# Differential attention without softmax division: unnormalised weights and row sums carried into the head norm's statistic

A Trainium2 kernel in raw Bass, reviewed for correctness before it was run.

## The reference

~~~python
import math
import jax, jax.numpy as jnp
from jax import lax
import numpy as np
D_MODEL = 1024
BATCH = 1
SEQ = 512
DEPTH = 2
MEM_LEN = 256
N_MIXERS = 2
N_A = (DEPTH + N_MIXERS - 1) // N_MIXERS
N_B = DEPTH // N_MIXERS
ROPE_THETA = 10000.0
NORM_EPS = 1e-6
DA_HEADS = D_MODEL // 128
DA_QK_DIM = 64
DA_V_DIM = 2 * DA_QK_DIM
DA_Q_BLOCK = 128
DB_PAIRS = ((128, 1), (512, 4), (2048, 16))
DB_SLOTS = 8
DB_HEAD_DIM = 128
DB_Q_BLOCK = 64
XA_HEADS = 4
XA_HEAD_DIM = D_MODEL // XA_HEADS
D_FF = 4 * D_MODEL
kernel_name = 'hybrid_diff_dilated_encoder'
def rms_norm(x, g):
    xf = x.astype(jnp.float32)
    y = xf * lax.rsqrt(jnp.mean(xf * xf, axis=-1, keepdims=True) + NORM_EPS)
    return (y * g.astype(jnp.float32)).astype(x.dtype)
def rope(t, positions):
    dh = t.shape[-1]
    inv = ROPE_THETA ** (-jnp.arange(0, dh, 2, dtype=jnp.float32) / dh)
    ang = positions.astype(jnp.float32)[..., None] * inv
    ang = ang.reshape(ang.shape[:2] + (1,) * (t.ndim - 3) + (dh // 2,))
    cos, sin = jnp.cos(ang), jnp.sin(ang)
    tf = t.astype(jnp.float32)
    t1, t2 = tf[..., : dh // 2], tf[..., dh // 2:]
    return jnp.concatenate([t1 * cos - t2 * sin, t1 * sin + t2 * cos], axis=-1).astype(t.dtype)
def diff_attention(h, positions, w_qkv, lam, subln_g, w_o, lambda_init):
    B, S, _ = h.shape
    H, dq, dv = DA_HEADS, DA_QK_DIM, DA_V_DIM
    qkv = h @ w_qkv
    q, k, v = jnp.split(qkv, [H * 2 * dq, 2 * H * 2 * dq], axis=-1)
    q = rope(q.reshape(B, S, H, 2, dq), positions)
    k = rope(k.reshape(B, S, H, 2, dq), positions)
    v = v.reshape(B, S, H, dv)
    lamf = lam.astype(jnp.float32)
    lam_full = jnp.exp(jnp.sum(lamf[0] * lamf[1])) - jnp.exp(jnp.sum(lamf[2] * lamf[3])) + lambda_init
    nblk = S // DA_Q_BLOCK
    qb = q.reshape(B, nblk, DA_Q_BLOCK, H, 2, dq).transpose(1, 0, 2, 3, 4, 5)
    scale = dq ** -0.5
    def block(qi):
        s = jnp.einsum('bqhcd,bkhcd->bhcqk', qi, k).astype(jnp.float32) * scale
        p = jax.nn.softmax(s, axis=-1)
        a = (p[:, :, 0] - lam_full * p[:, :, 1]).astype(v.dtype)
        return jnp.einsum('bhqk,bkhd->bqhd', a, v)
    o = lax.map(block, qb)
    o = o.transpose(1, 0, 2, 3, 4).reshape(B, S, H, dv)
    o = rms_norm(o, subln_g) * (1.0 - lambda_init)
    return o.reshape(B, S, H * dv) @ w_o
def banded_attention(q, k, v, radius):
    N, L, H, Dh = q.shape
    QB = DB_Q_BLOCK
    nb = -(-L // QB)
    Lp = nb * QB
    KB = QB + 2 * radius
    q = jnp.pad(q, ((0, 0), (0, Lp - L), (0, 0), (0, 0)))
    kpad = ((0, 0), (radius, Lp - L + radius), (0, 0), (0, 0))
    k = jnp.pad(k, kpad)
    v = jnp.pad(v, kpad)
    idx = (jnp.arange(nb) * QB)[:, None] + jnp.arange(KB)[None, :]
    kb = k[:, idx]
    vb = v[:, idx]
    qb = q.reshape(N, nb, QB, H, Dh)
    rel = jnp.arange(KB)[None, :] - radius - jnp.arange(QB)[:, None]
    key_pos = idx - radius
    mask = (jnp.abs(rel) <= radius)[None] & ((key_pos >= 0) & (key_pos < L))[:, None, :]
    s = jnp.einsum('nbqhd,nbkhd->nbhqk', qb, kb).astype(jnp.float32) * (Dh ** -0.5)
    s = jnp.where(mask[None, :, None], s, -jnp.inf)
    m = jnp.max(s, axis=-1, keepdims=True)
    p = jnp.exp(s - m)
    den = jnp.sum(p, axis=-1, keepdims=True)
    o = jnp.einsum('nbhqk,nbkhd->nbqhd', (p / den).astype(v.dtype), vb)
    lse = (m + jnp.log(den))[..., 0]
    o = o.reshape(N, Lp, H, Dh)[:, :L]
    lse = lse.transpose(0, 1, 3, 2).reshape(N, Lp, H)[:, :L]
    return o, lse
def dilated_group(q, k, v, dilation, radius):
    B, S, H, Dh = q.shape
    L = S // dilation
    def split(t):
        return t.reshape(B, L, dilation, H, Dh).transpose(0, 2, 1, 3, 4).reshape(B * dilation, L, H, Dh)
    o, lse = banded_attention(split(q), split(k), split(v), radius)
    o = o.reshape(B, dilation, L, H, Dh).transpose(0, 2, 1, 3, 4).reshape(B, S, H, Dh)
    lse = lse.reshape(B, dilation, L, H).transpose(0, 2, 1, 3).reshape(B, S, H)
    return o, lse
def dilated_attention(h, positions, w_qkv, w_o):
    B, S, _ = h.shape
    G, H, Dh = len(DB_PAIRS), DB_SLOTS, DB_HEAD_DIM
    qkv = (h @ w_qkv).reshape(B, S, 3, G, H, Dh)
    q = rope(qkv[:, :, 0], positions)
    k = rope(qkv[:, :, 1], positions)
    v = qkv[:, :, 2]
    outs, lses = [], []
    for g, (window, dil) in enumerate(DB_PAIRS):
        o, lse = dilated_group(q[:, :, g], k[:, :, g], v[:, :, g], dil, (window // 2) // dil)
        outs.append(o)
        lses.append(lse)
    wts = jax.nn.softmax(jnp.stack(lses), axis=0)
    o = jnp.einsum('gbsh,gbshd->bshd', wts, jnp.stack(outs).astype(jnp.float32)).astype(h.dtype)
    return o.reshape(B, S, H * Dh) @ w_o
def memory_cross_attention(h, mem, mem_g, wq, wkv, wo):
    B, S, _ = h.shape
    H, Dh = XA_HEADS, XA_HEAD_DIM
    M = mem.shape[1]
    mn = rms_norm(mem, mem_g)
    q = (h @ wq).reshape(B, S, H, Dh)
    kv = (mn @ wkv).reshape(B, M, 2, H, Dh)
    s = jnp.einsum('bqhd,bkhd->bhqk', q, kv[:, :, 0]).astype(jnp.float32) * (Dh ** -0.5)
    p = jax.nn.softmax(s, axis=-1).astype(h.dtype)
    o = jnp.einsum('bhqk,bkhd->bqhd', p, kv[:, :, 1])
    return o.reshape(B, S, H * Dh) @ wo
def squared_relu_mlp(h, w_up, w_down):
    return jnp.square(jax.nn.relu(h @ w_up)) @ w_down
def setup_inputs(seed: int = 0) -> dict:
    key = jax.random.key(seed)
    ks = jax.random.split(key, 24)
    def gain(k, shape):
        return 1.0 + 0.05 * jax.random.normal(k, shape, jnp.float32)
    def weight(k, shape, fan_in):
        return jax.random.normal(k, shape, jnp.float32) * (fan_in ** -0.5)
    D = D_MODEL
    da_w = DA_HEADS * DA_V_DIM
    db_w = len(DB_PAIRS) * DB_SLOTS * DB_HEAD_DIM
    xa_w = XA_HEADS * XA_HEAD_DIM
    x = jax.random.normal(ks[0], (BATCH, SEQ, D), jnp.float32)
    mem = jax.random.normal(ks[1], (BATCH, MEM_LEN, D), jnp.float32)
    positions = (jnp.arange(SEQ, dtype=jnp.int32)[None, :]
                 + jax.random.randint(ks[2], (BATCH, 1), 0, 1024, dtype=jnp.int32))
    return {
        'x': x,
        'mem': mem,
        'positions': positions,
        'mix_pre_g': gain(ks[3], (DEPTH, D)),
        'mix_post_g': gain(ks[4], (DEPTH, D)),
        'da_w_qkv': weight(ks[5], (N_A, D, 3 * da_w), D),
        'da_lambda': 0.1 * jax.random.normal(ks[6], (N_A, 4, DA_QK_DIM), jnp.float32),
        'da_subln_g': gain(ks[7], (N_A, DA_V_DIM)),
        'da_w_o': weight(ks[8], (N_A, da_w, D), da_w),
        'db_w_qkv': weight(ks[9], (N_B, D, 3 * db_w), D),
        'db_w_o': weight(ks[10], (N_B, DB_SLOTS * DB_HEAD_DIM, D), DB_SLOTS * DB_HEAD_DIM),
        'xa_pre_g': gain(ks[11], (DEPTH, D)),
        'mem_g': gain(ks[12], (DEPTH, D)),
        'xa_wq': weight(ks[13], (DEPTH, D, xa_w), D),
        'xa_wkv': weight(ks[14], (DEPTH, D, 2 * xa_w), D),
        'xa_wo': weight(ks[15], (DEPTH, xa_w, D), xa_w),
        'xa_post_g': gain(ks[16], (DEPTH, D)),
        'ffn_pre_g': gain(ks[17], (DEPTH, D)),
        'w_up': weight(ks[18], (DEPTH, D, D_FF), D),
        'w_down': weight(ks[19], (DEPTH, D_FF, D), D_FF),
        'ffn_post_g': gain(ks[20], (DEPTH, D)),
    }
def reference(x, mem, positions, mix_pre_g, mix_post_g, da_w_qkv, da_lambda, da_subln_g, da_w_o,
              db_w_qkv, db_w_o, xa_pre_g, mem_g, xa_wq, xa_wkv, xa_wo, xa_post_g,
              ffn_pre_g, w_up, w_down, ffn_post_g):
    for i in range(DEPTH):
        j = i // N_MIXERS
        h = rms_norm(x, mix_pre_g[i])
        if i % N_MIXERS == 0:
            lambda_init = 0.8 - 0.6 * math.exp(-0.3 * i)
            mix = diff_attention(h, positions, da_w_qkv[j], da_lambda[j], da_subln_g[j], da_w_o[j], lambda_init)
        else:
            mix = dilated_attention(h, positions, db_w_qkv[j], db_w_o[j])
        x = x + rms_norm(mix, mix_post_g[i])
        h = rms_norm(x, xa_pre_g[i])
        x = x + rms_norm(memory_cross_attention(h, mem, mem_g[i], xa_wq[i], xa_wkv[i], xa_wo[i]), xa_post_g[i])
        h = rms_norm(x, ffn_pre_g[i])
        x = x + rms_norm(squared_relu_mlp(h, w_up[i], w_down[i]), ffn_post_g[i])
    return x
_drawn_inputs = setup_inputs
def setup_inputs(seed=0):
    import zlib
    import numpy as np
    out = dict(_drawn_inputs(seed))
    spreads = {}
    factors = {}
    for name, (base, spread) in spreads.items():
        noise = np.random.default_rng([zlib.crc32(name.encode()), seed]).standard_normal(out[name].shape)
        drawn = base * np.exp(spread * noise) if base else spread * noise
        out[name] = __import__('jax').numpy.asarray(drawn.astype(out[name].dtype))
    for name, factor in factors.items():
        out[name] = (out[name] * factor).astype(out[name].dtype)
    return out
~~~

## The kernel before

This version passed the check below.

Parts that the change does not touch are left out, as marked.

~~~python
import math
from contextlib import ExitStack
import numpy as np
import concourse.bass as bass
from concourse import mybir
D = 1024
S = 512
MEM = 256
P = 128
KT = D // P
NB = 512
EPS = 1e-6
THETA = 10000.0
DA_HEADS, DA_DQ = 8, 64
LAMBDA_INIT = 0.8 - 0.6 * math.exp(-0.3 * 0)
GROUPS, DB_DH = 3, 128
HALF = 4
DIL = 4
RADIUS = 64
XA_HEADS, XA_DH = 4, 256
XB = XA_DH // P
FF = 4 * D
CHUNKS = FF // D
MASKED = -1.0e37
LAYER_GAINS = ["mix_pre_g", "mix_post_g", "xa_pre_g", "mem_g", "xa_post_g", "ffn_pre_g", "ffn_post_g"]
# ... lines 26 to 48 left out
UNITS, TOTAL_UNITS = numbered(
    ["qkv0", "o0", "kv0", "xq0", "xo0", "ff0", "qkv1a", "qkv1b", "o1", "kv1", "xq1", "xo1", "ff1"],
    [6, 2, 4, 2, 2, 2 * CHUNKS + 2, 3 * GROUPS, 3 * GROUPS, 2, 4, 2, 2, 2 * CHUNKS + 2])
SPLIT_NAMES = ["pre0", "o0", "mem0", "xpre0", "xo0", "fpre0", "ff0", "pre1", "o1", "mem1", "xpre1", "xo1",
               "fpre1", "ff1"]
SPLITS, _ = numbered(SPLIT_NAMES, [KT * CHUNKS if n.startswith("ff") else KT for n in SPLIT_NAMES])
STAGED_NAMES = [n for n in SPLIT_NAMES if n[:2] in ("me", "ff")]
STAGED, _ = numbered(STAGED_NAMES, [KT * CHUNKS if n.startswith("ff") else KT for n in STAGED_NAMES])
STAT_NAMES = ["pre0", "mem0", "mix0", "xpre0", "xa0", "fpre0", "ff0",
              "pre1", "mix1", "xpre1", "xa1", "fpre1", "ff1"]
STATS, _ = numbered(STAT_NAMES, [1] * len(STAT_NAMES))
STAT_BEFORE = {"pre0": UNITS["qkv0"] + 1, "mem0": UNITS["o0"], "ff0": UNITS["qkv1a"], "pre1": UNITS["qkv1a"] + 1, "ff1": TOTAL_UNITS}
# ... lines 61 to 63 left out
PLAN = [(None, None), (None, None), (0, None), (1, None), (None, 0), (2, None), (None, 1), (3, None), (None, 2),
        (4, None), (None, 3), (5, None), (None, 4), (6, None), (None, 5), (7, None),
        (None, 6), (None, 7), (None, 8)]
FIRST_PLANNED = PLAN.index((0, None))
X_LOADS = [(0, 1), (1, 2)] + [(k, k + 2) for k in range(2, KT, 2)]
FIRST_PAIRS = {0: (0,), 2: (1,), 3: (2,), 4: (3,)}
BOUNDARIES = {"xa0": 0, "ff0": 1, "xa1": 2, "ff1": 3}
HALVED = (0, 1, 2)
HALVES = (slice(0, S // 2), slice(S // 2, S))
FRONT, BACK = HALVES
COLUMN_TILE = 32
WARM_MATMULS = 12
FRONT_PAIRS = {1: 1, 3: 2, 6: 3}
LATE_TILES = range(KT // 2, KT)
PRODUCTS = 7
QUARTER = P * HALF
MIXED_UNITS = 2 * (CHUNKS - 1)
P_A11, P_T2, P_T1, P_T3, P_A21, P_T4, P_A22 = range(PRODUCTS)
BANK_OF = (0, 1, 2, 3, 0, 3, 2)
SUMS, FIRSTS, JOINS = 4, 2, 4
SUM_OF = {P_T2: 2, P_T1: 1, P_T3: 4, P_A22: 3}
FOLDED = 7
NEVER = 9
UPPER, LOWER = slice(0, HALF), slice(HALF, KT)
INPUT_QUARTERS = ((UPPER, FRONT), (LOWER, FRONT), (LOWER, BACK))
SUM_QUARTERS = ((UPPER, FRONT), (UPPER, BACK), (LOWER, BACK), (LOWER, FRONT))
A11, A21, A22 = range(3)
LINE_PAD = 176
LATE_RESTS = ((), (2, 3), (4, 5), ())
REGION = 9 * KT * 256
T1, T3, T2, T4 = range(4)
SUMMED_BY_DVE = {"xpre0": 7, "fpre0": 6, "pre1": 6, "xpre1": 7, "fpre1": 6}
POOLED = {n: SUMMED_BY_DVE.get(n, 4 if n[:2] in ("xa", "ff") else 1 if n == "pre0" else KT) for n in STAT_NAMES}
# ... lines 97 to 111 left out
def build(nc, x, mem, positions, gains, consts, lam, subln_g, da_w_qkv, da_w_o, db_w_qkv, db_w_o,
          xa_wq, xa_wkv, xa_wo, w_up, w_down, out):
    f32, f32r, bf16, i32 = mybir.dt.float32, mybir.dt.float32r, mybir.dt.bfloat16, mybir.dt.int32
    ACT = mybir.ActivationFunctionType
    ALU = mybir.AluOpType
    AX = mybir.AxisListType
    def tiles(w):
        return w.rearrange("(r a p) (n c) -> r n p a c", a=2, p=P, c=NB)
    with ExitStack() as ctx:
        def sb(name, shape, dt=f32, scope=ctx):
            return scope.enter_context(nc.sbuf_tensor(name, shape, dt))
        def sem(name):
            return ctx.enter_context(nc.semaphore(name))
# ... lines 125 to 142 left out
            q1 = sb("q1", [P, GROUPS, HALF, S], scope=scope)
            k1 = sb("k1", [P, GROUPS, HALF, S], scope=scope)
            v1 = sb("v1", [P, GROUPS, S // P, HALF * P], scope=scope)
        with ExitStack() as scope:
            xq = sb("xq", [P, KT, S], scope=scope)
            xk = sb("xk", [P, KT, MEM], scope=scope)
            xv = sb("xv", [P, MEM // P, D], scope=scope)
            sb("mem_pad", [P, LINE_PAD], scope=scope)
            mem_hi = sb("mem_hi", [P, KT, MEM], f32r, scope=scope)
            mem_lo = sb("mem_lo", [P, KT, MEM], f32r, scope=scope)
            mem_sb = sb("mem_sb", [P, KT, MEM], scope=scope)
            mem_sq = sb("mem_sq", [P, KT, MEM], scope=scope)
        with ExitStack() as scope:
            ff_hi = sb("ff_hi", [P, KT, S], f32r, scope=scope)
            ff_lo = sb("ff_lo", [P, KT, S], f32r, scope=scope)
            sb("t_pad", [P, LINE_PAD], scope=scope)
            with ExitStack() as inner:
                angles_sb = sb("angles_sb", [P, 4, S], scope=inner)
            t_hi = sb("t_hi", [P, 4, HALF, S // 2], f32r, scope=scope)
            t_lo = sb("t_lo", [P, 4, HALF, S // 2], f32r, scope=scope)
        sb("region", [P, REGION])
        cos_sb = sb("cos_sb", [P, 1, S])
        sin_sb = sb("sin_sb", [P, 1, S])
        posf = sb("posf", [P, S])
        mask = sb("mask", [P, DIL, S], bf16)
        stage = sb("stage", [P, 2, S])
        half = sb("half", [P, 2, S])
        rstd = sb("rstd", [P, S])
        gain = sb("gain", [P, 2 * len(LAYER_GAINS), KT])
        cst = sb("cst", [P, 4])
        lam_sb = half[:, 1, 0:4 * DA_DQ].rearrange("p (a b) -> p a b", a=4)
        lam_w = sb("lam_w", [P, 8])
        subg = sb("subg", [P, 2])
        ones = sb("ones", [P, P])
        ident = sb("ident", [P, P])
        phase4 = sb("phase4", [P, DIL])
        eps = sb("eps", [P, 1])
        rstd_mem = sb("rstd_mem", [P, MEM])
        rstd_cols = sb("rstd_cols", [P, 2 * DIL])
        small = sb("small", [P, 2, 8])
        with ExitStack() as scope:
            e_sb = sb("e_sb", [P, 3, 1024], scope=scope)
            pT_sb = sb("pT_sb", [P, 2, S], scope=scope)
        with ExitStack() as scope:
            el_sb = sb("el_sb", [P, 3, S], scope=scope)
            near_sb = sb("near_sb", [P, 2, 2 * P], scope=scope)
            far_sb = sb("far_sb", [P, 2, 2, S], scope=scope)
        with ExitStack() as scope:
            ex_sb = sb("ex_sb", [P, 4, MEM], scope=scope)
            pxT_sb = sb("pxT_sb", [P, 2, MEM], scope=scope)
        sq = sb("sq", [P, KT, S])
        ps = ctx.enter_context(nc.psum_tensor("ps", [P, 8, NB], f32))
# ... lines 195 to 282 left out
        class Attention:
            def __init__(self, name, heads, blocks, dilated=False, narrow=False, first_bank=0):
                self.heads, self.steps, self.blocks = heads, S // P, blocks
                self.first_bank, self.turned_bank = first_bank, 4 - first_bank
# ... lines 287 to 306 left out
            def score_bank(self, t):
                return self.first_bank + 2 * (t % 2)
            def out_bank(self, h):
                return self.turned_bank + 2 + h % 2
            def narrow_scores(self, t):
# ... lines 312 to 563 left out
        def _(act):
# ... lines 565 to 587 left out
            def hidden_squares(b, layer, ii=0):
# ... lines 589 to 596 left out
                act.wait_ge(lo_ready, ii * KT + (split + n))
                nc.scalar.activation(stage_row, hidden_sb, ACT.Square).then_inc(staged, 2)
                act.wait_ge(staged, ii * KT + (first + n + 2))
                nc.scalar.activation(ff_hi[:, m:m + 2, :], stage[:, :, :], ACT.Copy).then_inc(hi_ready, 2)
            def mixed_block(b, layer, ii=0, next_unit=None, follows=True):
                bank = ps[:, 4 * (b % 2), 0:S // 2]
                n = first_tile(b)
                for i in range(PRODUCTS):
                    if i in (P_A11, P_A21):
                        act.wait_ge(product_done, of_block(b, PRODUCTS, i + 1, ii))
                    if i == P_A11:
                        if b > 0:
                            act.wait_ge(product_joined, of_block(b - 1, JOINS, 1, ii))
                        nc.scalar.activation(first_sb, bank, ACT.Copy).then_inc(first_read, 1)
                    if i == P_A21:
                        act.wait_ge(staged, ii * KT + (STAGED[f"ff{layer}"] + n))
                        nc.scalar.activation(hidden_sb[:, 0:S // 2], bank, ACT.Relu).then_inc(first_read, 1)
                    if next_unit is None:
                        mixed_head(b + 1, i, ii)
# ... lines 616 to 619 left out
                if next_unit is not None:
                    hidden_squares(b, layer, ii)
            def unit(u, bank=None, ii=0, nb=4, between=None, done=2,
                     second=2, tables_of=None, first_steps=None, after=None, next_block=None):
                for j in range(2):
# ... lines 625 to 628 left out
                for m in range(5):
# ... lines 630 to 644 left out
                    if between and m in (1, 3):
                        between(2 + m // 2)
            def copies(u, dst, nb=4, width=NB, scale=None, squares_at=None, between=None, second=2, first_steps=None, done=2):
                def bank(m):
                    src = ps[:, 4 * (u % 2) + m, 0:width]
                    act.wait_ge(bank_done, 4 * u + (m + 1) * (4 // nb))
                    if squares_at is not None:
                        nc.scalar.activation(sq[:, squares_at + m, 0:width], src, ACT.Square).then_inc(sq_ready, 1)
                    nc.scalar.activation(dst(m), src, ACT.Copy, scale=scale(m) if scale else 1.0
                                         ).then_inc(bank_out[u % 2], 4 // nb)
                unit(u, bank, nb=nb, between=between, done=done, second=second, first_steps=first_steps)
            def root(name, dst=rstd):
                n, width = STATS[name], dst.shape[-1]
                act.wait_ge(stat_done, n + 1)
                nc.scalar.activation(dst[:, :], ps[:, stat_bank(name), 0:width], ACT.Ln,
                                     bias=eps[:, 0:1], scale=1.0 / D).then_inc(ln_done, 1)
                act.wait_ge(ln_done, n + 1)
                nc.scalar.activation(dst[:, :], dst[:, :], ACT.Exp, scale=-0.5).then_inc(rstd_ready, 1)
            def staged_head(name, k, dst, width=S):
                act.wait_ge(staged, STAGED[name] + k + 1)
                nc.scalar.activation(dst[:, k, :], stage[:, k % 2, 0:width], ACT.Copy).then_inc(hi_ready, 1)
            def renew(layer, gains_name, k, x_new):
                if k is not None and 0 <= k < KT:
                    x_new(k)
                    nc.scalar.activation(act_hi[:, k, :], x_sb[:, k, :], ACT.Copy,
                                         scale=gcol(layer, gains_name, k)).then_inc(hi_ready, 1)
                    nc.scalar.activation(sq[:, k, :], x_sb[:, k, :], ACT.Square).then_inc(sq_ready, 1)
            def post_norm(post):
                return lambda k: wait_added(act, post, k)
            def root_front(name):
                b = BOUNDARIES[name]
                act.wait_ge(stat_front, b + 1)
                nc.scalar.activation(rstd[:, FRONT], half_stat(name, 0), ACT.Ln,
                                     bias=eps[:, 0:1], scale=1.0 / D).then_inc(ln_front, 1)
                act.wait_ge(ln_front, b + 1)
                nc.scalar.activation(rstd[:, FRONT], rstd[:, FRONT], ACT.Exp, scale=-0.5).then_inc(rstd_front, 1)
            def root_back(name):
                n = STATS[name]
                act.wait_ge(stat_done, n + 1)
                nc.scalar.activation(rstd[:, BACK], half_stat(name, 1), ACT.Ln,
                                     bias=eps[:, 0:1], scale=1.0 / D).then_inc(ln_done, 1)
                act.wait_ge(ln_done, n + 1)
                nc.scalar.activation(rstd[:, BACK], rstd[:, BACK], ACT.Exp, scale=-0.5).then_inc(rstd_ready, 1)
            def renew_front(b, layer, gains_name, k):
                act.wait_ge(x_front, KT * b + k + 1)
                nc.scalar.activation(act_hi[:, k, FRONT], x_sb[:, k, FRONT], ACT.Copy,
                                     scale=gcol(layer, gains_name, k)).then_inc(hi_front, 1)
                nc.scalar.activation(sq[:, k, FRONT], x_sb[:, k, FRONT], ACT.Square)
            def renew_back(post, layer, gains_name, k):
                wait_added(act, post, k)
                nc.scalar.activation(act_hi[:, k, BACK], x_sb[:, k, BACK], ACT.Copy,
                                     scale=gcol(layer, gains_name, k)).then_inc(hi_ready, 1)
                nc.scalar.activation(sq[:, k, BACK], x_sb[:, k, BACK], ACT.Square).then_inc(sq_ready, 1)
            def boundary(name, post, layer, gains_name, v, square_front, square_back, back_at):
                b = BOUNDARIES[name]
# ... lines 700 to 721 left out
            def sines(layer):
                source = angles_sb if layer else y_sb
                act.wait_ge(angles, 2 * layer + 1)
                s = C_SIGN1 if layer else C_SIGN0
                nc.scalar.activation(sin_sb[:, 0, :], source[:, 2, :], ACT.Sin, scale=cst[:, s:s + 1]).then_inc(tables, 1)
                act.wait_ge(angles, 2 * layer + 2)
                nc.scalar.activation(cos_sb[:, 0, :], source[:, 3, :], ACT.Sin).then_inc(tables, 1)
                nc.scalar.preload_act_table_set("natural_log_exp_and_others")
            def attention(a, exp, started, *events):
                for t in range(started, a.n + max(e[0] for e in events) + 1 if events else started + 1):
                    if t < a.n:
                        act.wait_ge(a.taken, t + 1)
                        if t > a.lag:
                            act.wait_ge(a.turned, t - a.lag)
                        exp(a, t)
                    if a.lag <= t < a.n + a.lag:
                        n = t - a.lag
                        act.wait_ge(a.turned, n + 1)
                        if n >= 2:
                            act.wait_ge(a.weighed, n - 1)
                        if a.dilated:
                            turned_dilated(a, n)
                        else:
                            nc.scalar.activation(a.p[:, n % 2, 0:a.blocks * P], a.turned_all(n),
                                                 ACT.Copy).then_inc(a.pT, 1)
                    for after, event in events:
                        h, off = divmod(t - after, a.steps)
                        if off == 0 and 1 <= h <= a.heads:
                            event(a, h - 1)
            def last_pairs(u):
                def event(a, h):
                    if h == a.heads - 1:
                        for j in range(1, 4):
                            heads_of(4 * u + j)
                return event
            def second_pair(u):
                def event(a, h):
                    if h == 0:
                        heads_of(4 * u + 1)
                return event
            def turned_dilated(a, n):
                bank = a.turned_all(n)
                nc.scalar.activation(near_sb[:, n % 2, :], bank[:, 0:2 * P], ACT.Copy).then_inc(a.pT, 1)
                h, t = divmod(n, a.steps)
                for g in range(2):
                    nc.scalar.activation(tile_of(far_sb[:, h % 2, g, :], t), tile_columns(bank[:, (2 + g) * P:(3 + g) * P], t),
                                         ACT.Copy).then_inc(a.pT, 1)
            def tile_columns(ap, t):
                if t < DIL - 1:
                    return ap.rearrange("p (r j) -> p r j", r=DIL)
                return ap.rearrange("p (r c i) -> p r c i", r=DIL, c=2)
            def exp_diff(a, t):
                for c in range(2):
                    nc.scalar.activation(a.e[:, t % (a.lag + 1), c * S:(c + 1) * S], ps[:, a.score_bank(t) + c, :], ACT.Exp,
                                         bias=small[:, t % 2, 2 + c:3 + c],
                                         accum_out=small[:, t % 2, 4 + c:5 + c]).then_inc(a.exps, 1)
            def exp_cross(a, t):
                nc.scalar.activation(a.e[:, t % (a.lag + 1), 0:MEM], a.narrow_scores(t), ACT.Exp,
                                     bias=small[:, t % 2, 2:3],
                                     accum_out=small[:, t % 2, 4:5]).then_inc(a.exps, 1)
            def exp_dilated(a, t):
                w = a.blocks * P
                nc.scalar.activation(a.e[:, t % 3, 0:w], a.e[:, t % 3, 0:w], ACT.Exp,
                                     bias=small[:, t % 2, 2:3], scale=-1.0,
                                     accum_out=small[:, t % 2, 4:5]).then_inc(a.exps, 1)
            def by_token(ap):
                return ap.rearrange("p (l r) -> p r l", r=DIL)
            def by_column(ap):
                return ap.rearrange("p (r l) -> p r l", r=DIL)
            def dilated_to_y(a, h):
                act.wait_ge(a.weighed, a.steps * (h + 1))
                nc.scalar.activation(by_token(y_sb[:, h, :]), by_column(ps[:, a.out_bank(h), :]),
                                     ACT.Copy).then_inc(a.o_out, 1)
            def dilated_split(a, h):
                act.wait_ge(a.weighed, a.steps * (h + 1))
                nc.scalar.activation(by_token(act_hi[:, HALF + h, :]), by_column(ps[:, a.out_bank(h), :]),
                                     ACT.Copy).then_inc(hi_ready, 1)
            def first_half_split(k):
                def event(a, h):
                    if h == 0:
                        act.wait_ge(att_l[0].o_out, k + 1)
                        nc.scalar.activation(act_hi[:, k, :], y_sb[:, k, :], ACT.Copy).then_inc(hi_ready, 1)
                return event
            def diff_out(a, h):
                act.wait_ge(a.weighed, a.steps * (h + 1))
                if h >= 2:
                    act.wait_ge(sub_stat, h - 1)
                nc.scalar.activation(stage[:, h % 2, :], ps[:, att_d.out_bank(h), :], ACT.Square).then_inc(sub_sq, 1)
                nc.scalar.activation(y_sb[:, h, :], ps[:, att_d.out_bank(h), :], ACT.Copy).then_inc(a.o_out, 1)
            def diff_root(a, h):
                act.wait_ge(sub_stat, h + 1)
                if h >= 2:
                    act.wait_ge(sub_y, h - 1)
                nc.scalar.activation(half[:, h % 2, :], ps[:, att_d.out_bank(h), :], ACT.Ln, bias=eps[:, 0:1],
                                     scale=1.0 / P).then_inc(sub_ln, 1)
                act.wait_ge(sub_ln, h + 1)
                nc.scalar.activation(half[:, h % 2, :], half[:, h % 2, :], ACT.Exp,
                                     scale=-0.5).then_inc(sub_rstd, 1)
            def diff_head(a, h):
                act.wait_ge(sub_y, h + 1)
                nc.scalar.activation(act_hi[:, h, :], y_sb[:, h, :], ACT.Copy).then_inc(hi_ready, 1)
            def head_split(a, h):
                act.wait_ge(a.weighed, a.steps * (h + 1))
                for b in range(XB):
                    nc.scalar.activation(act_hi[:, XB * h + b, :], ps[:, a.cross_bank(XB * h + b), :], ACT.Copy).then_inc(hi_ready, 1)
            nc.scalar.preload_act_table_set("natural_log_exp_and_others")
            heads_of(0)
            act.wait_ge(gain_loaded, 16)
            for k in range(KT):
                renew(0, "mix_pre_g", k, lambda k: wait_loaded(act, k))
                if k == 0:
                    heads_of(1)
            u = UNITS["qkv0"]
            def gather(j):
                if j == 1:
                    act.wait_ge(sq_parts, 1)
                    nc.scalar.activation(stage[:, 0, :], ps[:, stat_bank("pre0"), :], ACT.Copy,
                                         scale=1.0 / COLUMN_TILE).then_inc(sq_gathered, 1)
            unit(u, lambda m: root("pre0") if m == 0 else None, between=gather, second=0, tables_of=0)
            act.wait_ge(lam_sums, 2)
            nc.scalar.activation(lam_w[:, 2:4], lam_w[:, 0:2], ACT.Exp).then_inc(lam_exp, 1)
            for n in range(1, 4):
                unit(u + n)
                if n == 2:
                    act.wait_ge(mem_loaded, 16)
                    for k in range(KT):
                        nc.scalar.activation(mem_sq[:, k, :], mem_sb[:, k, :], ACT.Square).then_inc(sq_ready, 1)
            copy_columns(u + 4, 1)
            def memory_root(j):
# ... lines 851 to 857 left out
            for layer in range(2):
# ... lines 859 to 916 left out
                def square_front(k):
                    act.wait_ge(front_done, 4 * BOUNDARIES[f"xa{layer}"] + (k - 4 | 1) + 1)
                    nc.scalar.activation(sq[:, k, FRONT], half_bank(v, k - 4, 0),
                                         ACT.Square).then_inc(sq_front, 1)
                def square_back(k):
                    act.wait_ge(bank_done, 4 * v + (k - 4 | 1) + 1)
                    nc.scalar.activation(sq[:, k, BACK], half_bank(v, k - 4, 1),
                                         ACT.Square).then_inc(sq_ready, 1)
                for j in range(2, 4):
                    heads_of(4 * v + j)
                boundary(f"xa{layer}", 3 * layer + 1, layer, "ffn_pre_g", v, square_front, square_back, 5)
                u, first, split = UNITS[f"ff{layer}"], STAGED[f"ff{layer}"], SPLITS[f"ff{layer}"]
                def squares_of(up, c):
                    def bank(m):
                        n = 4 * up + m
                        act.wait_ge(bank_out[(u + up) % 2], banks_out(u + up, m, c * 2))
                        act.wait_ge(hi_ready, c * KT + (split + n - 1))
                        act.wait_ge(lo_ready, c * KT + (split + n - 1))
                        nc.scalar.activation(stage[:, n % 2, :], half[:, n % 2, :], ACT.Square).then_inc(staged, 1)
                        act.wait_ge(staged, c * KT + (first + n + 1))
                        nc.scalar.activation(ff_hi[:, n, :], stage[:, n % 2, :], ACT.Copy).then_inc(hi_ready, 1)
                    return bank
                def first_bank(m):
# ... lines 940 to 973 left out
                for j in range(2):
                    heads_of(4 * v + 2 + j)
                    for k in (2 * j, 2 * j + 1):
                        act.wait_ge(bank_out[(v - 1) % 2], banks_out(v - 1, k))
                        nc.scalar.activation(sq[:, k, :], y_sb[:, k, :], ACT.Square).then_inc(sq_ready, 1)
                def share_square_front(k):
                    act.wait_ge(share_front, 4 * layer + k - 3)
                    nc.scalar.activation(sq[:, k, FRONT], y_sb[:, k, FRONT], ACT.Square).then_inc(sq_front, 1)
                def share_square_back(k):
                    act.wait_ge(bank_out[v % 2], banks_out(v, k - 4))
                    nc.scalar.activation(sq[:, k, BACK], y_sb[:, k, BACK], ACT.Square).then_inc(sq_ready, 1)
                boundary(f"ff{layer}", 2, 1 if layer == 0 else None, "mix_pre_g", v,
                         share_square_front, share_square_back, 3)
        @block.vector
        def _(dve):
# ... lines 989 to 1136 left out
            def post_normed_front(b, post, layer, gains_name, i):
                in_banks = post % 3 == 1 and i >= 4
                v = UNITS[f"xo{layer}"] + 1
                nc.vector.scalar_tensor_tensor(
                    y_sb[:, i, FRONT], half_bank(v, i - 4, 0) if in_banks else y_sb[:, i, FRONT],
                    gcol(layer, gains_name, i), rstd[:, FRONT], ALU.mult, ALU.mult).then_inc(y_front, 1)
                dve.wait_ge(y_front, KT * b + i + 1)
                nc.vector.tensor_tensor(x_sb[:, i, FRONT], x_sb[:, i, FRONT], y_sb[:, i, FRONT],
# ... lines 1145 to 1203 left out
            def scale_tables(layer, factor):
# ... lines 1205 to 1207 left out
                for table in (cos_sb, sin_sb):
                    nc.vector.scalar_tensor_tensor(table[:, 0, :], table[:, 0, :], factor, rstd[:, :],
                                                   ALU.mult, ALU.mult).then_inc(tables_scaled, 1)
                scalings += 2
                dve.wait_ge(tables_scaled, scalings)
            def unscale_tables(factor):
# ... lines 1214 to 1216 left out
                for table in (cos_sb, sin_sb):
                    nc.vector.tensor_scalar(table[:, 0, :], table[:, 0, :], factor, None,
                                            ALU.mult).then_inc(tables_scaled, 1)
                scalings += 2
                dve.wait_ge(tables_scaled, scalings)
# ... lines 1222 to 1228 left out
            def reduced_angles(layer):
# ... lines 1230 to 1234 left out
                step(nc.vector.scalar_tensor_tensor(turns, r, -1.0, r, ALU.mult, ALU.max))
                nc.vector.tensor_scalar(cosine, turns, -1.0, math.pi / 2, ALU.mult, ALU.add).then_inc(angles, 1)
            def attention(a, take, probs, steps, *events):
                def mid(ins):
                    a.mids += 1
                    ins.then_inc(a.mid, 1)
                    dve.wait_ge(a.mid, a.mids)
                for t in steps:
                    if t < a.n:
# ... lines 1244 to 1259 left out
            def second_pair(u):
# ... lines 1261 to 1263 left out
                return event
            def take_max(a, t, mid):
                if a.narrow:
                    scores, count = a.narrow_scores(t), 1
                else:
                    scores, count = ps[:, a.score_bank(t):a.score_bank(t) + 2, :], 2
                nc.vector.tensor_reduce(small[:, t % 2, 2:2 + count], scores, AX.X, ALU.max,
                                        negate=True).then_inc(a.taken, 1)
            def take_masked(a, t, mid):
                if t >= 3:
                    dve.wait_ge(a.turned, t - 2)
                w, b = a.blocks * P, a.score_bank(t)
                nc.vector.tensor_tensor_reduce(
                    out=a.e[:, t % 3, 0:w], in0=ps[:, b:b + 2, :].rearrange("p b c -> p (b c)")[:, 0:w],
                    in1=mask[:, t % DIL, :], scale=-DB_DH ** -0.5, scalar=3.0e38, op0=ALU.add, op1=ALU.min,
                    accum_out=small[:, t % 2, 2:3]).then_inc(a.taken, 1)
            def probs_plain(a, t, mid):
                dve.wait_ge(a.exps, t + 1)
                mid(nc.vector.reciprocal(small[:, t % 2, 6:7], small[:, t % 2, 4:5]))
                e = a.e[:, t % (a.lag + 1), 0:a.blocks * P]
                nc.vector.tensor_scalar(e, e, small[:, t % 2, 6:7], None, ALU.mult).then_inc(a.probs, 1)
            def probs_diff(a, t, mid):
                s = small[:, t % 2]
                e = a.e[:, t % 3]
                dve.wait_ge(a.exps, 2 * t + 2)
                mid(nc.vector.reciprocal(s[:, 6:8], s[:, 4:6]))
                mid(nc.vector.tensor_scalar(e[:, S:2 * S], e[:, S:2 * S], s[:, 7:8], lam_w[:, 5:6], ALU.mult, ALU.mult))
                nc.vector.scalar_tensor_tensor(e[:, 0:S], e[:, 0:S], s[:, 6:7], e[:, S:2 * S], ALU.mult,
                                               ALU.add).then_inc(a.probs, 1)
            dve.wait_ge(gain_loaded, 16)
            def x_is_loaded(k):
                wait_loaded(dve, k)
            rests_of(0)
            for k in range(KT):
                normed_rest("pre0", 0, "mix_pre_g", k, x_is_loaded)
                if k == 1:
                    rests_of(1)
            def angles_between(layer):
                def between(j):
                    if j == 0:
                        if layer == 0:
                            prepare()
                        whole_turns(layer)
                    if j == 1:
                        reduced_angles(layer)
                return between
            def prepare():
                nonlocal steps
                dve.wait_ge(small_loaded, 64)
                nc.vector.tensor_copy(posf[:, :], half[:, 0, :].bitcast(i32)).then_inc(dve_step, 1)
                steps += 1
                nc.vector.tensor_scalar(subg[:, 1:2], subg[:, 0:1], 1.0 - LAMBDA_INIT, None, ALU.mult)
                step(nc.vector.tensor_tensor(lam_sb[:, 0, :], lam_sb[:, 0, :], lam_sb[:, 1, :], ALU.mult))
                step(nc.vector.tensor_tensor(lam_sb[:, 2, :], lam_sb[:, 2, :], lam_sb[:, 3, :], ALU.mult))
                for n in range(2):
                    nc.vector.tensor_reduce(lam_w[:, n:n + 1], lam_sb[:, 2 * n, :], AX.X, ALU.add).then_inc(lam_sums, 1)
                dve.wait_ge(constants, 4)
                step(nc.vector.tensor_reduce(phase4[:, :], ident[:, :].rearrange("p (a b) -> p b a", b=DIL), AX.X, ALU.add))
# ... lines 1322 to 1335 left out
            def diff_scale(h):
                dve.wait_ge(sub_rstd, h + 1)
                nc.vector.scalar_tensor_tensor(y_sb[:, h, :], y_sb[:, h, :], subg[:, 1:2], half[:, h % 2, :],
                                               ALU.mult, ALU.mult).then_inc(sub_y, 1)
            def diff_rest(h):
                if h not in LATE_RESTS[1] + LATE_RESTS[2]:
# ... lines 1342 to 1356 left out
            for layer in range(2):
# ... lines 1358 to 1433 left out
                def relus_of(up, c):
                    def bank(m):
                        n = 4 * up + m
                        in_halves = up == 0 and isinstance(c, int) and c == 0
# ... lines 1438 to 1452 left out
                def share_of(u, down, c=0):
                    v = u + down
                    def bank(m):
                        tile = y_sb[:, 4 * down + m, :]
                        dve.wait_ge(bank_done, c * 8 + (4 * v + m + 1))
# ... lines 1458 to 1526 left out
        def _(pe):
# ... lines 1528 to 1731 left out
            def statistic_gathered():
                pe.wait_ge(sq_gathered, 1)
                nc.tensor.matmul(ps[:, stat_bank("pre0"), :], ones[:, :], stage[:, 0, :],
                                 start=True, stop=True).then_inc(stat_done, 1)
            pe.wait_ge(constants, 4)
            u = UNITS["qkv0"]
            for n in range(WARM_MATMULS):
                nc.tensor.matmul(ps[:, 4, 0:P], ones[:, :], ident[:, :], start=True, stop=True)
            for n in range(4):
                if n == 1:
                    statistic_gathered()
                unit(u + n, act_hi, act_lo, SPLITS["pre0"], last_bank=sums_read("pre0") if n == 1 else None,
                     early=(n == 0), before_pair={0: {3: statistic_parts}, 3: {2: lambda: columns(u + 4)}}.get(n, {}))
            pe.wait_ge(cols_read, 1)
            unit(u + 4, act_hi, act_lo, SPLITS["pre0"], tokens=natural)
            def scores_diff(h, s, t):
                for c in range(2):
                    r = slice(c * DA_DQ, (c + 1) * DA_DQ)
                    last = nc.tensor.matmul(ps[:, 2 * (t % 2) + c, :], q0[r, h, s * P:(s + 1) * P], k0[r, h, :],
                                            start=True, stop=True)
                return last
            def weigh_diff(h, s, n):
                for b in range(S // P):
                    last = nc.tensor.matmul(ps[:, att_d.out_bank(h), s * P:(s + 1) * P], v0[:, b, h * P:(h + 1) * P],
                                            p_of(att_d, n, b), start=(b == 0), stop=(b == S // P - 1))
                return last
            def head_stat(h):
                pe.wait_ge(sub_sq, h + 1)
                pe.wait_ge(att_d.o_out, h + 1)
                nc.tensor.matmul(ps[:, att_d.out_bank(h), :], ones[:, :], stage[:, h % 2, :], start=True,
                                 stop=True).then_inc(sub_stat, 1)
            def values_out():
                last_v = UNITS["qkv0"] + 5
                pe.wait_ge(bank_out[last_v % 2], banks_out(last_v, 3))
            diff = (att_d, scores_diff, att_d.exps, 2, weigh_diff, o_read(sub_ln), values_out, head_stat)
            def diff_starts():
                pe.wait_ge(ln_done, STATS["mem0"] + 1)
                pe.wait_ge(rope_done, 16)
                pe.wait_ge(bank_out[(u + 4) % 2], banks_out(u + 4, 3))
                attention(range(2), *diff)
            unit(u + 5, act_hi, act_lo, SPLITS["pre0"], tokens=natural,
                 before_pair={2: lambda: statistic("mem0", squares=mem_sq), 3: diff_starts})
            attention(range(2, att_d.n), *diff)
            pe.wait_ge(att_d.exps, 2 * (att_d.n - 1))
            def last_scores_read():
                pe.wait_ge(att_d.exps, 2 * att_d.n)
            def diff_ends():
                attention(range(att_d.n, att_d.n + 4), *diff)
            def last_head_stat():
                attention(range(att_d.n + 4, att_d.n + 5), *diff)
            for layer in range(2):
                if layer == 1:
                    split = SPLITS["pre1"]
                    for h in range(2):
                        u = UNITS["qkv1a" if h == 0 else "qkv1b"]
# ... lines 1787 to 1893 left out
                xo = UNITS[f"xo{layer}"]
                pe.wait_ge(a.exps, a.n)
                def last_head_read():
                    pe.wait_ge(lo_ready, SPLITS[f"xo{layer}"] + XB * (XA_HEADS - 1))
# ... lines 1898 to 1925 left out
MASK_STEPS = 1 + DIL * 16 + 2 + 1 + 2 * DIL
def kernel(**inputs):
# ... lines 1928 to 1948 left out
    for name, value in arrays.items():
        aps[name] = nc.dram_tensor(f"in_{name}", value.shape, mybir.dt.from_np(value.dtype), kind="ExternalInput").ap()
    out = nc.dram_tensor("out_0", (P, KT, S), mybir.dt.float32, kind="ExternalOutput").ap()
# ... lines 1952 to 1956 left out
~~~

## The change

The head RMS norm cancels any per-query factor, so the first softmax need not be divided by its row sum d0. VectorE now forms e0 − λ·(d0/d1)·e1, with one [P,1] multiply in place of a pass over half a row of scores. The epsilon term must then grow by d0². ScalarE writes diag(d0²) into `sums_sb`, and a second accumulating matmul with `ones` adds it to the squared outputs, which are pre-scaled by 1/(P·EPS). `Ln` with scale EPS then gives the log of mean(o'²) + EPS·d0². `sums_sb` takes the bytes of `mask`, which the dilated layer needs later.

~~~diff
--- before.py
+++ after.py
@@ -163,8 +163,10 @@
         sb("region", [P, REGION])
         cos_sb = sb("cos_sb", [P, 1, S])
         sin_sb = sb("sin_sb", [P, 1, S])
         posf = sb("posf", [P, S])
+        with ExitStack() as scope:
+            sums_sb = sb("sums_sb", [P, 2, S], scope=scope)
         mask = sb("mask", [P, DIL, S], bf16)
         stage = sb("stage", [P, 2, S])
         half = sb("half", [P, 2, S])
         rstd = sb("rstd", [P, S])
@@ -743,12 +745,21 @@
                             turned_dilated(a, n)
                         else:
                             nc.scalar.activation(a.p[:, n % 2, 0:a.blocks * P], a.turned_all(n),
                                                  ACT.Copy).then_inc(a.pT, 1)
+                    if a is att_d and 1 <= t <= a.n:
+                        squared_sum(a, t - 1)
                     for after, event in events:
                         h, off = divmod(t - after, a.steps)
                         if off == 0 and 1 <= h <= a.heads:
                             event(a, h - 1)
+            def squared_sum(a, t):
+                h, s = divmod(t, a.steps)
+                if h >= 2 and s == 0:
+                    act.wait_ge(sub_stat, h - 1)
+                act.wait_ge(a.exps, 2 * t + 1)
+                nc.scalar.activation(sums_sb[:, h % 2, s * P:(s + 1) * P], ident[:, :], ACT.Square,
+                                     scale=small[:, t % 2, 4:5])
             def last_pairs(u):
                 def event(a, h):
                     if h == a.heads - 1:
                         for j in range(1, 4):
@@ -805,16 +816,17 @@
             def diff_out(a, h):
                 act.wait_ge(a.weighed, a.steps * (h + 1))
                 if h >= 2:
                     act.wait_ge(sub_stat, h - 1)
-                nc.scalar.activation(stage[:, h % 2, :], ps[:, att_d.out_bank(h), :], ACT.Square).then_inc(sub_sq, 1)
+                nc.scalar.activation(stage[:, h % 2, :], ps[:, att_d.out_bank(h), :], ACT.Square,
+                                     scale=(P * EPS) ** -0.5).then_inc(sub_sq, 1)
                 nc.scalar.activation(y_sb[:, h, :], ps[:, att_d.out_bank(h), :], ACT.Copy).then_inc(a.o_out, 1)
             def diff_root(a, h):
                 act.wait_ge(sub_stat, h + 1)
                 if h >= 2:
                     act.wait_ge(sub_y, h - 1)
-                nc.scalar.activation(half[:, h % 2, :], ps[:, att_d.out_bank(h), :], ACT.Ln, bias=eps[:, 0:1],
-                                     scale=1.0 / P).then_inc(sub_ln, 1)
+                nc.scalar.activation(half[:, h % 2, :], ps[:, att_d.out_bank(h), :], ACT.Ln,
+                                     scale=EPS).then_inc(sub_ln, 1)
                 act.wait_ge(sub_ln, h + 1)
                 nc.scalar.activation(half[:, h % 2, :], half[:, h % 2, :], ACT.Exp,
                                      scale=-0.5).then_inc(sub_rstd, 1)
             def diff_head(a, h):
@@ -1285,11 +1297,11 @@
             def probs_diff(a, t, mid):
                 s = small[:, t % 2]
                 e = a.e[:, t % 3]
                 dve.wait_ge(a.exps, 2 * t + 2)
-                mid(nc.vector.reciprocal(s[:, 6:8], s[:, 4:6]))
-                mid(nc.vector.tensor_scalar(e[:, S:2 * S], e[:, S:2 * S], s[:, 7:8], lam_w[:, 5:6], ALU.mult, ALU.mult))
-                nc.vector.scalar_tensor_tensor(e[:, 0:S], e[:, 0:S], s[:, 6:7], e[:, S:2 * S], ALU.mult,
+                mid(nc.vector.reciprocal(s[:, 7:8], s[:, 5:6]))
+                mid(nc.vector.tensor_scalar(s[:, 6:7], s[:, 7:8], s[:, 4:5], lam_w[:, 5:6], ALU.mult, ALU.mult))
+                nc.vector.scalar_tensor_tensor(e[:, 0:S], e[:, S:2 * S], s[:, 6:7], e[:, 0:S], ALU.mult,
                                                ALU.add).then_inc(a.probs, 1)
             dve.wait_ge(gain_loaded, 16)
             def x_is_loaded(k):
                 wait_loaded(dve, k)
@@ -1757,10 +1769,11 @@
                 return last
             def head_stat(h):
                 pe.wait_ge(sub_sq, h + 1)
                 pe.wait_ge(att_d.o_out, h + 1)
-                nc.tensor.matmul(ps[:, att_d.out_bank(h), :], ones[:, :], stage[:, h % 2, :], start=True,
-                                 stop=True).then_inc(sub_stat, 1)
+                bank = ps[:, att_d.out_bank(h), :]
+                nc.tensor.matmul(bank, ones[:, :], stage[:, h % 2, :], start=True, stop=False)
+                nc.tensor.matmul(bank, ones[:, :], sums_sb[:, h % 2, :], start=False, stop=True).then_inc(sub_stat, 1)
             def values_out():
                 last_v = UNITS["qkv0"] + 5
                 pe.wait_ge(bank_out[last_v % 2], banks_out(last_v, 3))
             diff = (att_d, scores_diff, att_d.exps, 2, weigh_diff, o_read(sub_ln), values_out, head_stat)
~~~

## The check

The check is the build for the chip, then a run in the instruction-level simulator with its race detector on. The run must end, and the outputs must be finite and agree with the reference within bounds. The ways it can end:

A. it passes
B. a data race: two accesses to the same memory (SBUF, PSUM or DRAM) that nothing orders, a PSUM bank conflict among them
C. a semaphore race: a wait that different increments can meet, or an increment or clear that is not ordered with a wait and can change what the wait sees
D. deadlock or hang: instructions wait on each other for ever, whether the build finds the cycle, the simulator stops, or the run times out
E. NaN or inf turns up in an output or on the way
F. wrong values: finite, but they differ from the reference by more than the check allows
G. a read of memory that was never written or still holds another tile's data, or an access out of bounds
H. the build refuses the kernel: no space, an operand or instruction that the hardware rules do not allow, or a check of the builder such as low-precision accumulation
I. the chip stops the program with an error

## The review, before the run

**Algebra.** With o' = d0·o, the bank holds Σo'²/(P·EPS) + d0². `scale=EPS` turns this into mean(o'²) + EPS·d0², whose inverse root times o' is the reference norm. `lam_w[:, 5:6]` was already the signed factor that was added, so its sign still fits. d0 lies in [1, 512], so d0² stays below 2.7e5. The pre-scale is about 88, which is harmless in fp32. `ident` squared under `scale=d0` gives an exact diagonal.

**`small` column 4.** `exp_diff` writes it on ScalarE, and `squared_sum(t)` waits `a.exps >= 2*t+1`, the increment of the c=0 exponential.
- VectorE now reads it in the second instruction of `probs_diff`. That is still after `exps >= 2t+2`, and before the same later `take` that gates `exp(t+2)`.
- `squared_sum(t-1)` runs in loop t and the slot is rewritten by `exp_diff(t+1)`. This write-after-read has only ScalarE program order behind it, with no semaphore in between. The engine is strict FIFO, so it should hold.

**VectorE chain.** The reciprocal writes s7, `mid` waits, `tensor_scalar` writes s6, `mid` waits, then `scalar_tensor_tensor` reads s6. The output `e[:, 0:S]` coincides exactly with in1. The next `exp` on that `e` slot is t+3, which waits `turned >= t+1`, so the slot is free.

**`sums_sb` producer to consumer.** Head h's four blocks are written in loops 4h+1 to 4h+4. `diff_out(h)` needs `weighed >= 4(h+1)`, so it comes later in the ScalarE stream. Its `sub_sq` increment therefore covers the unsignalled writes, and `head_stat` waits `sub_sq >= h+1`. All 512 columns are filled. `1 <= t <= a.n` covers t−1 = 0..31 once each, the last in the loop's tail.

**`sums_sb` reuse.** At s == 0, h >= 2, the wait `sub_stat >= h-1` means `head_stat(h-2)` is finished. The increment moved to the second matmul, so it covers the new read.

**Deadlock.** ScalarE waits for `head_stat(h-2)` at loop 4h+1. The TensorE calls end with `range(att_d.n + 4, att_d.n + 5)`, which puts `head_stat(7)` at step 36 and `head_stat(h-2)` at step 4h. That is before the scores of step 4h+1, which `exp(4h+1)` already needed. The wait adds no cycle.

**PSUM.** `start=True, stop=False` then `start=False, stop=True` go back to back on one bank of 6 or 7. `Ln` reads after `sub_stat`. The bank's earlier readers are covered by the existing `sub_sq` and `o_out` waits.

**`ident` on ScalarE.** ScalarE has no `constants` wait of its own here. `a.taken` comes from VectorE after `dve.wait_ge(constants, 4)`, so the order is transitive.

**Build.** Both scalars are [P,1] fp32. Activation already takes AP scales (`gcol`, `cst`), and `Exp` already runs without a bias. `squared_sum` is a closure resolved at call time.

**Least trust: the overlay.** The scope closes before `mask` is allocated, so both share an address. `sums_sb` is 2·512·4 = 4096 bytes and `mask` is 4·512·2 = 4096 bytes. The overlay is safe only if the mask is built after `head_stat(7)`. The building code is not shown and the change adds no wait there.
- `phase4`, presumably an input to the mask, is ready early, in `prepare`. A build during layer 0 attention would therefore be possible, and it would race with ScalarE's writes. A build ordered wholly before attention would leave a corrupted mask.
- If the build follows the `mix0` sums, the chain through the o0 outputs orders it.
- The exact size match suggests the sharing was chosen against a known, later build. This rests on inference, not on a visible line.

Chances: A 0.62, B 0.22, C 0.02, D 0.04, E 0.02, F 0.05, G 0.01, H 0.02, I 0.00.

Forecast: A

## The result

The version failed with a data race.

~~~text
RaceCondition: Single-core race (core 0)
WRITE(small) without proper synchronization with prior op READ(small) which is Activation instruction #68, but this WRITE is only synchronized with Activation instructions through #64.
Prior Instruction I-2001 : ACT Activation wait:S[diff_exps]>=1 out=[dt.float32@sums_sb_set:[[1024, 128], [1, 128]]] in=[dt.float32@ident_set:[[128, 128], [1, 128]], 0, dt.float32@small_set+4:[[16, 128], [1, 1]], 0] func=ActivationFunctionType.Square 
Current Instruction I-2009 : ACT Activation wait:S[diff_taken]>=3 out=[dt.float32@e_sb_set+2048:[[3072, 128], [1, 512]], dt.float32@small_set+4:[[16, 128], [1, 1]]] in=[dt.float32@ps_set:[[4096, 128], [1, 512]], dt.float32@small_set+2:[[16, 128], [1, 1]], 1, 0] func=ActivationFunctionType.Exp  update:S[diff_exps]++1
~~~

## The repair

A later version passed the same check. Against the failing version:

~~~diff
--- before.py
+++ after.py
@@ -256,18 +256,19 @@
         first_read = sem("first_read")
         product_joined = sem("product_joined")
         hidden_relu = sem("hidden_relu")
         folded_base = sem("folded_base")
         folded_hi = sem("folded_hi")
         folded_sum = sem("folded_sum")
         folded_lo = sem("folded_lo")
         rope_done = sem("rope_done")
         sub_sq = sem("sub_sq")
+        sum_squared = sem("sum_squared")
         sub_stat = sem("sub_stat")
         sub_ln = sem("sub_ln")
         sub_rstd = sem("sub_rstd")
         sub_y = sem("sub_y")
         cols_done = sem("cols_done")
         cols_read = sem("cols_read")
         tables_scaled = sem("tables_scaled")
         x_loaded = [sem(f"x_loaded{j}") for j in range(len(X_LOADS))]
         gain_loaded = sem("gain_loaded")
@@ -752,19 +753,19 @@
                         h, off = divmod(t - after, a.steps)
                         if off == 0 and 1 <= h <= a.heads:
                             event(a, h - 1)
             def squared_sum(a, t):
                 h, s = divmod(t, a.steps)
                 if h >= 2 and s == 0:
                     act.wait_ge(sub_stat, h - 1)
                 act.wait_ge(a.exps, 2 * t + 1)
                 nc.scalar.activation(sums_sb[:, h % 2, s * P:(s + 1) * P], ident[:, :], ACT.Square,
-                                     scale=small[:, t % 2, 4:5])
+                                     scale=small[:, t % 2, 4:5]).then_inc(sum_squared, 1)
             def last_pairs(u):
                 def event(a, h):
                     if h == a.heads - 1:
                         for j in range(1, 4):
                             heads_of(4 * u + j)
                 return event
             def second_pair(u):
                 def event(a, h):
                     if h == 0:
@@ -776,18 +777,20 @@
                 h, t = divmod(n, a.steps)
                 for g in range(2):
                     nc.scalar.activation(tile_of(far_sb[:, h % 2, g, :], t), tile_columns(bank[:, (2 + g) * P:(3 + g) * P], t),
                                          ACT.Copy).then_inc(a.pT, 1)
             def tile_columns(ap, t):
                 if t < DIL - 1:
                     return ap.rearrange("p (r j) -> p r j", r=DIL)
                 return ap.rearrange("p (r c i) -> p r c i", r=DIL, c=2)
             def exp_diff(a, t):
+                if t >= 2:
+                    act.wait_ge(sum_squared, t - 1)
                 for c in range(2):
                     nc.scalar.activation(a.e[:, t % (a.lag + 1), c * S:(c + 1) * S], ps[:, a.score_bank(t) + c, :], ACT.Exp,
                                          bias=small[:, t % 2, 2 + c:3 + c],
                                          accum_out=small[:, t % 2, 4 + c:5 + c]).then_inc(a.exps, 1)
             def exp_cross(a, t):
                 nc.scalar.activation(a.e[:, t % (a.lag + 1), 0:MEM], a.narrow_scores(t), ACT.Exp,
                                      bias=small[:, t % 2, 2:3],
                                      accum_out=small[:, t % 2, 4:5]).then_inc(a.exps, 1)
             def exp_dilated(a, t):
@@ -1764,18 +1767,19 @@
                 return last
             def weigh_diff(h, s, n):
                 for b in range(S // P):
                     last = nc.tensor.matmul(ps[:, att_d.out_bank(h), s * P:(s + 1) * P], v0[:, b, h * P:(h + 1) * P],
                                             p_of(att_d, n, b), start=(b == 0), stop=(b == S // P - 1))
                 return last
             def head_stat(h):
                 pe.wait_ge(sub_sq, h + 1)
                 pe.wait_ge(att_d.o_out, h + 1)
+                pe.wait_ge(sum_squared, att_d.steps * (h + 1))
                 bank = ps[:, att_d.out_bank(h), :]
                 nc.tensor.matmul(bank, ones[:, :], stage[:, h % 2, :], start=True, stop=False)
                 nc.tensor.matmul(bank, ones[:, :], sums_sb[:, h % 2, :], start=False, stop=True).then_inc(sub_stat, 1)
             def values_out():
                 last_v = UNITS["qkv0"] + 5
                 pe.wait_ge(bank_out[last_v % 2], banks_out(last_v, 3))
             diff = (att_d, scores_diff, att_d.exps, 2, weigh_diff, o_read(sub_ln), values_out, head_stat)
             def diff_starts():
                 pe.wait_ge(ln_done, STATS["mem0"] + 1)
~~~

## Which parts matter

Each of these was run through the same check:

- only the part of the repair at lines 265 to 265 (from `sub_stat = sem("sub_stat")`) of the failing version: failed with a data race, as before
- the repair without its part at lines 761 to 761 (from `scale=small[:, t % 2, 4:5])`) of the failing version: deadlocked ("DeadlockException: Deadlock detected! / simulate(): machine quiescent with 47 timeline(s) still parked — deadlock: /   core 0 I-1045: parked on SemWait { wait: SyncWait { sync_type: semaphore, id: 113, ant_name: Some("sq_ready"), wait_mode: sem_ge_imm, wait_value: Some(18), wait_reg: None }, receive_overhead_ns: 8 }")
- the repair without its part at lines 785 to 785 (from `for c in range(2):`) of the failing version: failed with a data race, as before
- the repair without its part at lines 1773 to 1773 (from `bank = ps[:, att_d.out_bank(h), :]`) of the failing version: passed the check

## Why

**The fault.** `squared_sum` adds a new reader of `small` column 4 on ScalarE. Its `nc.scalar.activation(sums_sb[:, h % 2, s * P:(s + 1) * P], ident[:, :], ACT.Square, scale=small[:, t % 2, 4:5])` carries no `then_inc`. In the next trip `exp_diff`, for a step two later, writes the same column through `accum_out=small[:, t % 2, 4 + c:5 + c]`, and nothing waits for the Square.

**The message, counted out.** The prior instruction waits `S[diff_exps]>=1`. Since the wait is `2 * t + 1`, this is `squared_sum` for t = 0, reading `small_set+4`, slot 0. The current instruction waits `S[diff_taken]>=3`. Since the wait is `a.taken, t + 1`, this is `exp_diff(2)`. Its output at `e_sb_set+2048` is slot 2 of the 1024-wide `e` slots, and its accumulator goes to `small_set+4` because 2 % 2 = 0.

In ScalarE's code order, trip 1 issues the two exponentials of t = 1 and then the Square for t = 0. Trip 2 waits for `taken` and issues the exponential. The `turned` wait does not apply at t = 2, because the three `e` slots imply a lag of 2.

`taken >= 3` comes from VectorE. The increments of `exps` that VectorE and TensorE could have seen by then come from exponentials issued before the Square. The Square signals nothing itself, and no increment of a ScalarE instruction issued after it is in that chain. The tool says this as Activation #68 against "synchronized with Activation instructions through #64". The exact meaning of #64 is not worked out here.

The earlier version had no such pair. In the code shown, this attention's column 4 was read by VectorE's reciprocal and written by ScalarE. VectorE still reads it, but the new instruction adds a reader on the writing engine, where the handshake through VectorE does not cover it.

**The repair.** Two added lines do the work, and the `sem` declaration only makes them possible.
- `.then_inc(sum_squared, 1)` on the Square gives its completion a signal.
- `if t >= 2: act.wait_ge(sum_squared, t - 1)` in `exp_diff` waits for it. At trip t exactly t − 1 Squares have been issued, the last of them for t − 2, which is the reader of the slot about to be overwritten. The count is therefore exact and cannot wait for something later in the same stream.

The runs agree. The declaration alone still races. Without the wait the race remains. Without the increment the run deadlocks: `exp_diff(2)` waits for 1 on a semaphore that nothing raises, although the Square it needs stands before it in code order. The `sq_ready` line printed there is one of 47 parked timelines, and it is most likely downstream of ScalarE having stopped.

`pe.wait_ge(sum_squared, att_d.steps * (h + 1))` in `head_stat` is not needed by the check, since the repair without it passed. For TensorE's read of `sums_sb`, the checker accepts increments raised by later ScalarE instructions, such as `sub_sq`: the last wait in `exp_diff` asks for 30 Squares, so in that run no wait on `sum_squared` covers the last two.

The repair supplies a real completion order, so it does more than hide the report.

**Not settled.** The tool stops at the first conflict, so which later trips would also have been reported is not shown. Nor is it shown what values the failing version would have produced.

## On a chip

Nothing shown settles whether a chip would go wrong: no skill page measures a write after a read on ScalarE. The PSUM page calls ScalarE's queue strict FIFO, and the accumulator sums a 512-element row, so the later write probably lands after the 128-element Square has used its scale. The Trainium skill's VectorE page does report stale data in the opposite case, a ScalarE accumulator output used as the next instruction's `scale`, so queue order alone is no proof.

## The review in hindsight

The review found the exact pair and then let it go: "This write-after-read has only ScalarE program order behind it, with no semaphore in between. The engine is strict FIFO, so it should hold." It assumed that in-order issue counts as an ordering for the race detector, and did not check this.

The code argued against it. The change itself puts `act.wait_ge(a.exps, 2 * t + 1)` before the Square, a ScalarE wait on ScalarE's own exponential. `diff_root` likewise has `act.wait_ge(sub_ln, h + 1)` between `Ln` and `Exp` on one engine. Both of these are reads after writes. `squares_of` closes a write after a read in the same way: it waits for `hi_ready` before it rewrites a `stage` slot that an earlier ScalarE `Copy` read. The missing `then_inc` on the Square showed that this hazard had no such signal.

The 0.22 given to B seems to rest mainly on the overlay of `sums_sb` and `mask`, the part the review trusted least. The repair leaves that overlay untouched and the repaired version passes, so the check finds no fault in the overlay. The argument that `sub_sq` covers the writes of `sums_sb` agrees with the run without the `head_stat` wait. There the Squares do signal, but nothing waits for the last two, and the check still passed.

## What to carry to other kernels

When a change adds a compute reader of a rotating slot, find the next writer of that slot and name the semaphore or the explicit drain that carries the reader's completion to it, even when both run on one engine. A reader without an increment has no signal of its own. If an increment on a later instruction of its engine is meant to cover it, check that the next writer waits on a chain that includes that increment, and that the engine completes the two instructions in that order. Where reader and writer share an engine, count the wait so that it asks only for reads issued earlier in that stream: here t − 1 at trip t.
